# A change to a kernel

A Trainium2 kernel in Tile. Each change is traced through the code before it is run; then its result is given, and at the end why.

## The inputs

From the reference program:

~~~python
D_MODEL = 1024
BATCH = 1
SEQ = 1024
DEPTH = 2
GRID_W = 64
CTX_LEN = 256
N_MIXERS = 2
N_A = (DEPTH + N_MIXERS - 1) // N_MIXERS
N_B = DEPTH // N_MIXERS
LAST_CTX_READER = (DEPTH - 1) - ((DEPTH - 1) % N_MIXERS)
ALPHA = (2 * DEPTH) ** 0.25
BETA = (8 * DEPTH) ** -0.25
GLA_HEADS = 4
GLA_DK = D_MODEL // 2
GLA_DV = D_MODEL
GLA_DK_HEAD = GLA_DK // GLA_HEADS
GLA_DV_HEAD = GLA_DV // GLA_HEADS
GLA_RANK = 16
GLA_GATE_NORM = 16.0
GLA_CHUNK = GRID_W
GLA_Q_SCALE = GLA_DK_HEAD ** -0.5
GLA_CTX_COLS = GLA_DK + GLA_DV + 2 * GLA_RANK
GLA_IN = GLA_CTX_COLS + GLA_DK + GLA_DV
GM_WIDTH = 3 * D_MODEL
GM_GROUPS = 4
GM_CHUNK = 128
GM_ROWS_PER_CHUNK = GM_CHUNK // GRID_W
FFN_HIDDEN = -(-8 * D_MODEL // (3 * 256)) * 256
kernel_name = 'hybrid_gla_gmlp_prefix_dit'
_drawn_inputs = setup_inputs
def setup_inputs(seed: int = 0) -> dict:
    key = jax.random.key(seed)
    ks = jax.random.split(key, 24)
    D = D_MODEL
    def nrm(k, shape, s):
        return jax.random.normal(k, shape, jnp.float32) * s
    return {
        'x': nrm(ks[0], (BATCH, SEQ, D), 1.0),
        'c': nrm(ks[1], (BATCH, D), 1.0),
        'ctx': nrm(ks[2], (BATCH, CTX_LEN, D), 1.0),
        'c_ctx': nrm(ks[3], (D,), 1.0),
        'mod_w': nrm(ks[4], (DEPTH, D, 6 * D), 0.5 * D ** -0.5),
        'mod_b': nrm(ks[5], (DEPTH, 6 * D), 0.02),
        'ln_g': 1.0 + nrm(ks[6], (DEPTH, 2, D), 0.02),
        'ln_b': nrm(ks[7], (DEPTH, 2, D), 0.02),
        'gla_w_in': nrm(ks[8], (N_A, D, GLA_IN), D ** -0.5),
        'gla_w_decay': nrm(ks[9], (N_A, 2, GLA_RANK, GLA_DK), GLA_RANK ** -0.5),
        'gla_b_decay': 1.0 + nrm(ks[10], (N_A, 2, GLA_DK), 0.1),
        'gla_norm_g': 1.0 + nrm(ks[11], (N_A, GLA_DV_HEAD), 0.02),
        'gla_w_out': nrm(ks[12], (N_A, GLA_DV, D), BETA * GLA_DV ** -0.5),
        'gm_w_in': nrm(ks[13], (N_B, D, 2 * GM_WIDTH), D ** -0.5),
        'gm_ln_g': 1.0 + nrm(ks[14], (N_B, GM_WIDTH), 0.02),
        'gm_ln_b': nrm(ks[15], (N_B, GM_WIDTH), 0.02),
        'gm_w_s': nrm(ks[16], (N_B, GM_GROUPS, GM_CHUNK, GM_CHUNK), GM_CHUNK ** -0.5),
        'gm_b_s': 1.0 + nrm(ks[17], (N_B, GM_CHUNK, GM_GROUPS), 0.02),
        'gm_w_out': nrm(ks[18], (N_B, GM_WIDTH, D), BETA * GM_WIDTH ** -0.5),
        'ffn_w_gate': nrm(ks[19], (DEPTH, D, FFN_HIDDEN), D ** -0.5),
        'ffn_w_up': nrm(ks[20], (DEPTH, D, FFN_HIDDEN), D ** -0.5),
        'ffn_w_down': nrm(ks[21], (DEPTH, FFN_HIDDEN, D), BETA * FFN_HIDDEN ** -0.5),
    }
def setup_inputs(seed=0):
    import zlib
    import numpy as np
    out = dict(_drawn_inputs(seed))
    spreads = {}
    factors = {'ctx': 6.738,
     'c_ctx': 8.0,
     'mod_b': 4.215,
     'gla_w_decay': 4.64,
     'gla_b_decay': 8.0,
     'gla_norm_g': 39.487,
     'gm_ln_g': 47.88,
     'gm_ln_b': 50.073,
     'gm_b_s': 51.106}
    for name, (base, spread) in spreads.items():
        noise = np.random.default_rng([zlib.crc32(name.encode()), seed]).standard_normal(out[name].shape)
        drawn = base * np.exp(spread * noise) if base else spread * noise
        out[name] = __import__('jax').numpy.asarray(drawn.astype(out[name].dtype))
    for name, factor in factors.items():
        out[name] = (out[name] * factor).astype(out[name].dtype)
    return out
~~~

## The kernel

This version passes the check below. Parts that the changes do not touch are left out, as marked.

~~~python
import math
from contextlib import ExitStack
import concourse.bass as bass
import concourse.tile as tile
from concourse import mybir
from concourse._compat import with_exitstack
F32 = mybir.dt.float32
F32R = mybir.dt.float32r
U32 = mybir.dt.uint32
NOSYNC = mybir.DependencyInfo(mybir.DependencyClass.NoSync, mybir.DependencyReason.DATA)
AF = mybir.ActivationFunctionType
ALU = mybir.AluOpType
P = 128
D = 1024
NF = D // P
T = 1024
NT = T // P
LC = 256
NH = 4
DKH = 128
DVH = 256
RANK = 16
GATE_NORM = 16.0
CTX_COLS = 512 + 1024 + 32
HID = 2816
NHID = HID // P
GMW = 3072
NGM = GMW // P
GMG = 4
DEPTH = 2
ALPHA = (2 * DEPTH) ** 0.25
Q_SCALE = DKH ** -0.5
LN_EPS = 1e-5
RMS_EPS = 1e-6
FB = 6
NV = (3, 7)
FS = 2
FR = 10
BG = 2
EARLY = 4
# ... lines 41 to 47 stand in the diff
AHEAD = 17
LEAD = 3
LEADV = 2
# ... lines 51 to 57 stand in the diff
    tc: tile.TileContext,
    x, c, ctx_in, c_ctx, mod_w, mod_b, ln_g, ln_b,
    gla_w_in, gla_w_decay, gla_b_decay, gla_norm_g, gla_w_out,
    gm_w_in, gm_ln_g, gm_ln_b, gm_w_s, gm_b_s, gm_w_out,
    ffn_w_gate, ffn_w_up, ffn_w_down,
    cst, tri, msk,
    out,
):
    nc = tc.nc
    V = nc.vector
    S = nc.scalar
    G = nc.gpsimd
    PSUM = bass.MemoryType.PSUM
    DRAM = bass.MemoryType.DRAM
    cp = ctx.enter_context(tc.tile_pool(name="cp", bufs=1))
    rp = ctx.enter_context(tc.tile_pool(name="rp", bufs=6))
    wp = ctx.enter_context(tc.tile_pool(name="wp", bufs=6))
    zp = ctx.enter_context(tc.tile_pool(name="zp", bufs=33))
    sp = ctx.enter_context(tc.tile_pool(name="sp", bufs=8))
# ... lines 77 to 80 left out
    dr = ctx.enter_context(tc.tile_pool(name="dr", bufs=1, space=DRAM))
    cnt = [0]
    def nm(s):
        cnt[0] += 1
        return f"{s}_{cnt[0]}"
    def R(shape=(P, D), dt=F32):
        return rp.tile(list(shape), dt, tag="r", name=nm("raw"))
    def W(shape, dt=F32R):
        return wp.tile(list(shape), dt, tag="w", name=nm("w"))
    def Z(shape=(P, D), dt=F32, name="z"):
        return zp.tile(list(shape), dt, tag="z", name=nm(name))
    def SS(shape=(P, 512), dt=F32, name="s"):
        return sp.tile(list(shape), dt, tag="s", name=nm(name))
    def KK(shape=(P, P), dt=F32, name="k"):
        return kp.tile(list(shape), dt, tag="k", name=nm(name))
    def TT(n=8, name="t"):
        return tpool.tile([P, n], F32, tag="t", name=nm(name))
    def PM(shape=(P, 512)):
        return pm.tile(list(shape), F32, tag="pm", name=nm("pm"))
    def PA(shape=(P, 512)):
        return pa.tile(list(shape), F32, tag="pa", name=nm("pa"))
    def f32(ap):
        return ap.bitcast(F32)
    def sub_lo(lo, src, hi):
        V.tensor_tensor(out=lo, in0=src, in1=f32(hi), op=ALU.subtract)
    def mm3(ps, lhs, rhs, first, last):
        nc.tensor.matmul(ps, lhsT=lhs[0], rhs=rhs[0], start=first, stop=False)
        nc.tensor.matmul(ps, lhsT=lhs[0], rhs=rhs[1], start=False, stop=False)
        nc.tensor.matmul(ps, lhsT=lhs[1], rhs=rhs[0], start=False, stop=last)
    def mmf(ps, lhsT, rhs, first=True, last=True):
        nc.tensor.matmul(ps, lhsT=lhsT, rhs=rhs, start=first, stop=last)
# ... lines 112 to 126 left out
    ps = PA()
# ... lines 128 to 132 left out
    V.tensor_scalar(norm_col, norm_col, -0.5, None, op0=ALU.mult)
    def ada_acc(i, n):
        acc = Z(name="ada")
        brow = R()
        nc.sync.dma_start(brow[0:1, :], mod_b[i:i + 1, n * D:(n + 1) * D])
        for kt in range(NF):
            sc = cols0[:, 2 * kt:2 * kt + 1]
            raw = R()
            nc.sync.dma_start(raw, mod_w[i, kt * P:(kt + 1) * P, n * D:(n + 1) * D])
            if kt == 0:
                V.tensor_scalar(acc, raw, sc, None, op0=ALU.mult)
                V.tensor_tensor(out=acc[0:1, :], in0=acc[0:1, :], in1=brow[0:1, :], op=ALU.add)
            else:
                V.scalar_tensor_tensor(acc, raw, sc, acc, op0=ALU.mult, op1=ALU.add)
            if kt < NF - 1:
                yield
        return acc
    box = {}
    pending = []
    def background(steps):
        for _ in range(steps):
            if not pending:
                return
            try:
                next(pending[0])
            except StopIteration:
                pending.pop(0)
    def ada_col(acc, dst):
        ps = PA()
        for f in range(NF):
            mmf(ps[:, f:f + 1], acc[:, f * P:(f + 1) * P], ones[:, 0:1])
        V.tensor_copy(dst, ps[:, 0:NF])
    def ada_row(key, i, n):
        acc = yield from ada_acc(i, n)
        d = dr.tile([1, D], F32, name="row_" + key)
        for hh in range(2):
            sl = slice(hh * 512, (hh + 1) * 512)
            ps = PA()
            mmf(ps, ones, acc[:, sl])
            row = SS(name="grow")
            S.copy(row[0:1, :], ps[0:1, :])
            nc.sync.dma_start(d[:, sl], row[0:1, :])
        box[key] = d[0, :]
# ... lines 176 to 178 left out
    def next_cols(key, i, s, li, n_sh, n_sc):
        Sc, Bc = col_tile("S" + key), col_tile("B" + key)
# ... lines 181 to 183 left out
        V.tensor_scalar(Sc, Sc, 1.0, None, op0=ALU.add)
        t = TT(name="lb")
        o = 48 + (i * 2 + s) * 8
        V.tensor_tensor(out=t[:, 0:NF], in0=cols1[:, o:o + 8], in1=Sc, op=ALU.mult)
        V.tensor_tensor(out=Bc, in0=Bc, in1=t[:, 0:NF], op=ALU.add)
        V.scalar_tensor_tensor(Sc, Sc, -0.5, cols1[:, 32 + o:40 + o], op0=ALU.mult, op1=ALU.mult)
        box[key] = (Sc, Bc)
# ... lines 191 to 193 left out
    for n in range(2):
        rows, sums = PM(), Z((P, 2, 512), name="ada")
        for kt in range(NF):
            raw = R()
            nc.sync.dma_start(raw, mod_w[0, kt * P:(kt + 1) * P, n * D:(n + 1) * D])
            mmf(rows[0:2, :], cols0[:, 2 * kt:2 * kt + 2], raw[:, 0:512], kt == 0, kt == NF - 1)
            for cond in range(2):
                sc = cols0[:, 2 * kt + cond:2 * kt + cond + 1]
                if kt == 0:
                    V.tensor_scalar(sums[:, cond, :], raw[:, 512:1024], sc, None, op0=ALU.mult)
                else:
                    V.scalar_tensor_tensor(sums[:, cond, :], raw[:, 512:1024], sc, sums[:, cond, :],
                                           op0=ALU.mult, op1=ALU.add)
        mrow = SS(name="mrow")
        S.copy(mrow[0:2, :], rows[0:2, :])
        ps = PA((P, NF, 2))
# ... lines 210 to 213 left out
        for cond in range(2):
            V.tensor_tensor(out=(B0, S0)[n][cond], in0=ps[:, :, cond], in1=cols0[:, 18 + n * 8:26 + n * 8], op=ALU.add)
            if n == 1:
                V.tensor_scalar(S0[cond], S0[cond], 1.0, None, op0=ALU.add)
# ... lines 218 to 223 left out
    ps = PA()
    nc.tensor.transpose(ps[:, 0:112], vec1[0:112, :], ident[0:112, 0:112])
    V.tensor_copy(cols1, ps[:, 0:112])
    def new_a(half):
        return [[Z((P, 2, 512), F32R, "a") for _ in range(4)] for _ in range(2)]
    def make_a(src, Sc, Bc, dst, n):
        w = n * P
        for f in range(NF):
            ps = PA((P, w))
            for t in range(n):
                nc.tensor.transpose(ps[:, t * P:(t + 1) * P], src[t][:, f * P:(f + 1) * P], ident)
            av = SS((P, w), name="av")
            S.activation(av, ps, AF.Identity, scale=Sc[:, f:f + 1], bias=Bc[:, f:f + 1])
            hi, lo = dst(f)
            V.tensor_copy(hi, av)
            V.tensor_tensor(out=lo, in0=av, in1=f32(hi), op=ALU.subtract)
    A = [None, None]
    def a_dst(half):
        return lambda f: (A[half][0][f // 2][:, f % 2, :], A[half][1][f // 2][:, f % 2, :])
# ... lines 243 to 247 left out
    def a_dst2(tp):
        half, o = tp // 2, (tp % 2) * 256
        return lambda f: tuple(A[half][p][f // 2][:, f % 2, o:o + 256] for p in range(2))
    def load2(src, tp):
        ts = []
# ... lines 253 to 271 left out
    def w_col(w, c0):
        raw = R((P, NF, P))
        nc.sync.dma_start(raw, w[:, c0:c0 + P].rearrange("(k p) c -> p k c", p=P))
        hi, lo = W((P, NF, P)), W((P, NF, P))
# ... lines 276 to 278 left out
    def w_blk(w, c0):
        his, los = [], []
        for g in range(2):
# ... lines 282 to 284 left out
            hi, lo = W((P, 4, 256)), W((P, 4, 256))
# ... lines 286 to 290 left out
    def w_down(w, j, grow, after=None, early=False):
        raw = Z(name="wraw") if early else R()
        load = nc.sync.dma_start(raw, w[j * P:(j + 1) * P, :])
        if early:
            queue_after(load, after)
        G.tensor_tensor(out=raw, in0=raw, in1=grow, op=ALU.mult)
        hi, lo = Z(dt=F32R, name="wd"), Z(dt=F32R, name="wd") if early else W((P, D))
        queue_after(S.copy(hi, raw), after)
        sub_lo(lo, raw, hi)
        return hi, lo
    def queue_after(ins, after):
        if after is not None:
            tc.add_manual_dep(ins.ins, after.ins.name, NOSYNC, reason="slot order")
        return ins
# ... lines 305 to 331 left out
    def load_set(name, after):
        pre = S.preload_act_table_set(name)
        tc.add_manual_dep(pre.ins, after.ins.name, NOSYNC, reason="table set")
# ... lines 335 to 339 left out
    raw = R((P, NF, 32))
# ... lines 341 to 349 left out
        V.tensor_tensor(out=dst[64:96, :], in0=ps[64:96, :], in1=f32(dst[64:96, :]), op=ALU.subtract)
# ... lines 351 to 354 left out
    for half in range(2):
        ps = PM()
# ... lines 357 to 374 left out
    raw = R()
# ... lines 376 to 382 left out
    KQ = {}
    def qk_proj(c0, scale, key, half, ctile=None):
        tiles = KQ.setdefault(key, [None] * 4)
        for q in range(2):
            tiles[half * 2 + q] = Z((P, NH, 256), name=key)
        for h in range(NH):
# ... lines 389 to 391 left out
            for q in range(2):
                dst = tiles[half * 2 + q][:, h, :]
                src = ps[:, q * 256:(q + 1) * 256]
# ... lines 395 to 427 left out
    for _ in qk_proj(0, 1.0, "k", 1, kc):
        background(BG)
    ps = PM((P, LC))
    proj_col(ps, wa_v, ac_rhs)
    stack(ASC, ps, LC)
    for _ in v_proj(1, True):
        background(BG)
    def gates(d, stk, o):
        ps = PM()
# ... lines 437 to 439 left out
        after_set(S.activation(u, u, AF.Exp, scale=-1.0), expln)
        S.activation(u, u, AF.Ln, bias=1.0)
        V.scalar_tensor_tensor(u, ps, 0.0, u, op0=ALU.min, op1=ALU.subtract)
        g = Z((P, 2, 512), F32R, "g")
        S.copy(g[:, 0, :], u)
        G.tensor_tensor(out=g[:, 1, :], in0=u, in1=f32(g[:, 0, :]), op=ALU.subtract)
        return g
    def cums(ps, g, h, tmat):
        nc.tensor.matmul(ps, lhsT=g[:, 0, h * P:(h + 1) * P], rhs=tmat, start=True, stop=False)
        nc.tensor.matmul(ps, lhsT=g[:, 1, h * P:(h + 1) * P], rhs=tmat, start=False, stop=True)
# ... lines 450 to 469 left out
    def chain(steps):
        def decay(s):
            s["g"] = gates(s["d"], s["stk"], s["o"])
        def keys(s):
            tmat, s["e0"], s["dl"] = ((TFK, 2, 1), (TBK, 0, 128))[s["d"]]
            E = s["E"] = Z((P, 4, 256), name="E")
            for hp in range(2):
# ... lines 477 to 479 left out
                hs = slice(hp * 2, hp * 2 + 2)
# ... lines 481 to 491 left out
        def state(s):
            old, new, E = s["old"](), Z((P, NH, 256), name="S"), s["E"]
# ... lines 494 to 515 left out
        V.tensor_scalar(v, ss, scale, eps, op0=ALU.mult, op1=ALU.add)
# ... lines 517 to 529 left out
        V.scalar_tensor_tensor(y, w, 3.0, y, op0=ALU.subtract, op1=ALU.mult)
# ... lines 531 to 541 left out
    def stage1(n):
# ... lines 543 to 548 left out
        E = W((P, 8, P), F32)
# ... lines 550 to 555 left out
        V.tensor_tensor(out=Q[:, 1:4:2, :], in0=E[:, 1:4:2, :], in1=kh.to_broadcast([P, 2, P]), op=ALU.mult)
        V.tensor_tensor(out=Q[:, 4:6, :], in0=E[:, 4:6, :], in1=qh.to_broadcast([P, 2, P]), op=ALU.mult)
        G.tensor_tensor(out=Q[:, 6:7, :], in0=E[:, 6:7, :], in1=kh, op=ALU.mult)
# ... lines 559 to 567 left out
        V.tensor_tensor(out=X, in0=px[:, 0, :], in1=diag2, op=ALU.mult)
# ... lines 569 to 593 left out
        S.activation(junk, oh, AF.Square, accum_out=tk["ssq"][:, h:h + 1])
# ... lines 595 to 600 left out
    def row_tile(src, scale, after=None):
        row = Z(name="row")
        if scale == 1.0:
            queue_after(nc.sync.dma_start(row, src.partition_broadcast(P)), after)
            return row
        raw = R()
        nc.sync.dma_start(raw, src.partition_broadcast(P))
        queue_after(S.activation(row, raw, AF.Copy, scale=scale), after)
        return row
    def og_weights(fs, early=False):
        return [w_down(gla_w_out[0], f, box["g1t"], None, early) for f in fs]
    def og_lhs(fs, hl):
        for f in fs:
            hl.append([Z((P, T), F32R, "ogT") for _ in range(2)])
        for half in range(2):
            for f, h in zip(fs, hl):
# ... lines 617 to 619 left out
                sl = slice(half * 512, (half + 1) * 512)
# ... lines 621 to 624 left out
    def og_ops(fs):
        hl = []
        wds = box["wd0"] if fs[0] == 0 else og_weights(fs)
# ... lines 628 to 638 left out
                og["first"], og["steps"] = og_ops(OGB[0])
# ... lines 640 to 658 left out
    done, item = 0, 0
    for work in (qk_proj(CTX_COLS, Q_SCALE, "q", 1), qk_proj(0, 1.0, "k", 0), v_proj(0, False),
                 qk_proj(CTX_COLS, Q_SCALE, "q", 0)):
        for _ in work:
# ... lines 663 to 673 left out
    for _ in fwd:
        pass
    DT0, DT1, MT = PM, PA, PA
    def down_tok(t, lhs, wds):
        res = []
        for ch in range(2):
            ps = (DT0, DT1)[ch]()
            n = len(wds)
            for j in range(n):
                mm3(ps, lhs(j, t), [w[:, ch * 512:(ch + 1) * 512] for w in wds[j]], j == 0, j == n - 1)
            res.append(ps)
        return res
    def add_acc(acc, pss):
        for ch in range(2):
            sl = slice(ch * 512, (ch + 1) * 512)
            V.tensor_tensor(out=acc[:, sl], in0=acc[:, sl], in1=pss[ch], op=ALU.add)
    def stats_tok(acc):
        st = kp.tile([P, 2, 6], F32, tag="st", name=nm("st"))
        for ch in range(2):
            V.bn_stats(out=st[:, ch, :], in_=acc[:, ch * 512:(ch + 1) * 512])
        mv = TT(name="mv")
        V.bn_aggr(out=mv[:, 0:2], in_=st)
        return mv[:, 0:1], rstd(mv[:, 1:2], 1, 1.0, LN_EPS, True)
    TB, KR = {}, {}
    def new_op(name):
        TB[name] = [[Z((P, 2, 512), F32R, "t" + name.lower()) for _ in range(2)] for _ in range(2)]
    def turned(src, f):
        ps = MT()
        for t in range(4):
            nc.tensor.transpose(ps[:, t * P:(t + 1) * P], src[t][:, f * P:(f + 1) * P], ident)
        return ps
    def make_first(src, Sc, Bc):
        for g, name in enumerate(("B11", "B21")):
            new_op(name)
            KR[g] = [Z((P, 2, 512), F32, "kr") for _ in range(2)]
            for f in range(4):
                ff = g * 4 + f
                S.activation(KR[g][f // 2][:, f % 2, :], turned(src, ff), AF.Identity,
                             scale=Sc[:, ff:ff + 1], bias=Bc[:, ff:ff + 1])
                if f % 2:
                    hi, lo = [TB[name][p][f // 2] for p in range(2)]
                    S.copy(hi, KR[g][f // 2])
                    V.tensor_tensor(out=lo, in0=KR[g][f // 2], in1=f32(hi), op=ALU.subtract)
                    yield
    def make_second(src, Sc, Bc):
        for name in ("T1", "T2", "T3", "B22", "T4"):
            TB[name] = [[None] * 2 for _ in range(2)]
        for f in range(4):
            bs = []
            for g in range(2):
                ff = g * 4 + f
                bv = SS(name="bv")
                S.activation(bv, turned(src, ff), AF.Identity, scale=Sc[:, ff:ff + 1], bias=Bc[:, ff:ff + 1])
                bs.append(bv)
            k1, k2 = bs
            o1, o2 = [KR[g][f // 2][:, f % 2, :] for g in range(2)]
            t1, t2, t3 = [SS(name=n) for n in ("ta", "tb", "tc")]
            sub = ALU.subtract
            def split(name, v, e):
                for p in range(2):
                    if f % 2 == 0:
                        TB[name][p][f // 2] = Z((P, 2, 512), F32R, "t" + name.lower())
                hi, lo = [TB[name][p][f // 2][:, f % 2, :] for p in range(2)]
                S.copy(hi, v)
                e.tensor_tensor(out=lo, in0=v, in1=f32(hi), op=sub)
            V.tensor_tensor(out=t1, in0=k1, in1=o1, op=sub)
            V.tensor_tensor(out=t2, in0=k2, in1=t1, op=sub)
            split("T2", t2, V)
            split("T1", t1, V)
            V.tensor_tensor(out=t3, in0=k2, in1=k1, op=sub)
            V.tensor_tensor(out=t2, in0=o2, in1=t2, op=sub)
            split("T3", t3, G)
            split("B22", k2, G)
# ... lines 747 to 755 left out
    def w_ops(first, second, s3, split, lead):
        a11, a12 = first()
        sub, add = ALU.subtract, ALU.add
        yield split(a11)
        if lead:
            yield split(a12)
        a21, a22 = second()
        s3 = s3()
        G.tensor_tensor(out=s3, in0=a11, in1=a21, op=sub)
        V.tensor_tensor(out=a21, in0=a21, in1=a22, op=add)
        V.tensor_tensor(out=a11, in0=a21, in1=a11, op=sub)
        yield split(a11)
        yield split(a21)
        if not lead:
            yield split(a12)
        G.tensor_tensor(out=a12, in0=a12, in1=a11, op=sub)
        yield split(s3)
        yield split(a12)
        yield split(a22)
    slow = []
    def hp():
        return tc.high_priority(30)
    def step():
        if slow:
            slow[0] -= 1
            if slow[0] < 0:
                slow[0] = slow[2] - 1
                if next(slow[1], 1) == 1:
                    slow.clear()
    def run_units(units, lead):
        gens = [u[0](True) for u in units[:lead]] or [units[0][0](False)]
        rs, xss = [{} for _ in units], [{} for _ in units]
        def prod(n, p, op):
            _, product, acc_of, _ = units[n]
            xs, r = xss[n], rs[n]
            new = p[2] not in xs
            if new:
                xs[p[2]] = acc_of(p[2])
            product(xs[p[2]], op, p[1], new)
            step()
            def piece(k):
                r[k] = [SS(name=k) for _ in xs[p[2]]]
                return zip(r[k], xs[p[2]])
            with hp():
                if p is P1:
                    for d, q in piece("p1"):
                        box["p1"] = S.copy(d, q)
                elif p is P6 or p is P7:
                    for (d, q), b in zip(piece("u2" if p is P6 else "u3"), r["p1"]):
                        V.tensor_tensor(out=d, in0=b, in1=q, op=ALU.add)
                elif p is P5:
                    for d, q in piece("e"):
                        S.copy(d, q)
        ops = [next(g) for g in gens]
        yield
        if lead:
            nxt = []
            for n in range(lead):
                prod(n, P1, ops[n])
                nxt.append(next(gens[n]))
            for n in range(lead):
                prod(n, P2, nxt[n])
            ops = []
            yield
        gen = gens[0]
        for n, (_, _, _, use) in enumerate(units):
            follow = None
            if n + 1 < len(units):
                follow = gens[n + 1] if n + 1 < lead else units[n + 1][0](False)
            new = []
            prods = REST if n < lead else PROD
            while len(ops) < len(prods):
                ops.append(next(gen))
            for m, p in enumerate(prods):
                prod(n, p, ops[m])
                if follow is not None and (n + 1 >= lead or m < 5):
                    new.append(next(follow))
            ops, gen = new, follow
            use(xss[n], rs[n])
            yield
    def unit_col(w, c0, use):
        def operands(lead):
            raws = []
            def load():
                for g in range(2):
                    raw = R((P, 4, 256))
                    nc.sync.dma_start(
                        raw, w[g * 512:(g + 1) * 512, c0:c0 + 256].rearrange("(k p) c -> p k c", p=P))
                    raws.append(raw)
                return [raw[:, :, 0:P] for raw in raws]
            return w_ops(load, lambda: [raw[:, :, P:256] for raw in raws], lambda: SS((P, 4, P), name="s3"),
                         split, lead)
        def split(src):
            op = W((P, 2, 4, P))
            S.copy(op[:, 0], src)
            sub_lo(op[:, 1], src, op[:, 0])
            return op
        def product(ps, op, i, first):
            for kt in range(4):
                for n, (a, b) in enumerate(((0, 0), (0, 1), (1, 0))):
                    nc.tensor.matmul(ps[0], lhsT=op[:, a, kt, :], rhs=t_op(i, kt, b),
                                     start=first and kt == 0 and n == 0, stop=kt == 3 and n == 2,
                                     skip_group_check=True)
        return operands, product, lambda x: [(PM, PM, PA)[x]()], use
    def half(t, w):
        return t[:, w * 512:(w + 1) * 512]
    def act_blocks(func, ga, gb, xs, r):
        S.activation(half(ga, 0), xs[0][0], func)
        V.tensor_tensor(out=half(gb, 0), in0=r["p1"][0], in1=xs[1][0], op=ALU.add)
        last = G.tensor_tensor(out=half(gb, 1), in0=r["u3"][0], in1=r["e"][0], op=ALU.add)
        V.tensor_tensor(out=half(ga, 1), in0=r["u2"][0], in1=xs[2][0], op=ALU.add)
        S.activation(half(ga, 1), half(ga, 1), func)
        S.activation(gb, gb, func)
        return last
    def mul_blocks(ga, gb, xs, r):
        def mul(e, dst, in1):
            e.tensor_tensor(out=dst, in0=dst, in1=in1, op=ALU.mult)
        mul(V, half(ga, 0), xs[0][0])
        for k, x, g, w in (("p1", 1, gb, 0), ("u2", 2, ga, 1)):
            t = r[k][0]
            V.tensor_tensor(out=t, in0=t, in1=xs[x][0], op=ALU.add)
            mul(V, half(g, w), t)
# ... lines 878 to 886 stand in the diff
            mean, y = stats_tok(a)
            if t in NV:
                V.tensor_scalar(a, a, mean, y, op0=ALU.subtract, op1=ALU.mult)
                return
            my = TT(name="my")[:, 0:1]
            V.scalar_tensor_tensor(my, mean, -1.0, y, op0=ALU.mult, op1=ALU.mult)
            S.activation(a, a, AF.Identity, scale=y, bias=my)
        def finish(half):
            ts = range(half * 4, half * 4 + 4)
            yield from (make_first, make_second)[half]([acc[t] for t in ts], *box[key])
            for t in ts:
                nc.sync.dma_start(xn_d[t * P:(t + 1) * P, :], acc[t])
        return norm, finish
    def finish_out(after):
        grow, brow = row_tile(ln_g[1, 1], -0.5, after), row_tile(ln_b[1, 1], 1.0, after)
        def norm(a, t):
            mean, y = stats_tok(a)
            cuts = 2 if t == NT - 1 else 1
            for n in range(cuts):
                w = D // cuts
                sl = slice(n * w, (n + 1) * w)
                V.scalar_tensor_tensor(a[:, sl], a[:, sl], mean, grow[:, sl], op0=ALU.subtract, op1=ALU.mult)
                V.scalar_tensor_tensor(a[:, sl], a[:, sl], y, brow[:, sl], op0=ALU.mult, op1=ALU.add)
                nc.sync.dma_start(out[0, t * P:(t + 1) * P, sl], a[:, sl])
        return norm, lambda half: iter(())
    def last_block(run, js, finish, units):
        run(js, range(4), True)
        first = finish(0)
        for n, t in enumerate(range(4, NT)):
            next(first, None)
            if n == 0:
                next(units, None)
            run(js, [t], True)
        for _ in first:
            pass
        second = finish(1)
        slow.extend([DELAY, second, GAP])
        next(units, None)
        slow.clear()
        for _ in second:
            pass
        for _ in units:
            pass
    def residual(i, s, xn_d):
        def start(after):
            grow = row_tile(ln_g[i, s], -0.5 * ALPHA, after)
            for t in range(NT):
                acc[t] = Z(name="acc")
                queue_after(nc.sync.dma_start(acc[t], xn_d[t * P:(t + 1) * P, :]), after)
                V.tensor_tensor(out=acc[t], in0=acc[t], in1=grow, op=ALU.mult)
# ... lines 937 to 988 stand in the diff
        lhs, wds, first = ops
        for t in ts:
            pss = down_tok(t, lhs, wds)
            if first:
                xt = R()
                nc.sync.dma_start(xt, x[0, t * P:(t + 1) * P, :])
                acc[t] = Z(name="acc")
                for ch in range(2):
                    sl = slice(ch * 512, (ch + 1) * 512)
                    V.scalar_tensor_tensor(acc[t][:, sl], xt[:, sl], ALPHA, pss[ch], op0=ALU.mult, op1=ALU.add)
            else:
                add_acc(acc[t], pss)
            if last:
                norm(acc[t], t)
    def ffn_units(i, h_d, steps):
        tiles = {}
        def gate(u):
            def use(xs, r):
                tiles[u] = [Z(name="gate"), Z(name="gate")]
                box["last"] = act_blocks(AF.Silu, *tiles[u], xs, r)
            return unit_col(ffn_w_gate[i], u * 256, use)
# ... lines 1010 to 1024 stand in the diff
        pass
    op = og["first"]
    for fs in OGB[1:]:
        nxt, steps = og_ops(fs)
        for t in range(NT):
            og_run(op, [t])
            for _ in range(2 * (t + 1) * len(fs) // NT - 2 * t * len(fs) // NT):
                next(steps)
        op = nxt
    pending += later[EARLY:]
    last_block(og_run, op, finish, ffn_units(0, h0_d, FBG))
# ... lines 1036 to 1042 stand in the diff
        def load(g, o):
            raw = R((P, 4, 256))
            nc.sync.dma_start(raw, w[g * 512:(g + 1) * 512, c0 + o:c0 + o + 256].rearrange("(k p) c -> p k c", p=P))
            return raw
        def operands(lead):
            return w_ops(lambda: [load(0, 0), load(1, 0)], lambda: [load(0, 256), load(1, 256)],
                         lambda: Z((P, 4, 256), name="s3"), split, lead)
        def split(src):
            hi, lo = W((P, 4, 256)), W((P, 4, 256))
            S.copy(hi, src)
            sub_lo(lo, src, hi)
            return hi, lo
        def product(ps, op, i, first):
            for h in range(2):
                for q in range(2):
                    o, t = ps[h][:, q * 256:(q + 1) * 256], h * 2 + q
                    for kt in range(4):
                        for n, (a, b) in enumerate(((0, 0), (0, 1), (1, 0))):
                            nc.tensor.matmul(o, lhsT=t_op(i, kt, b)[:, t * P:(t + 1) * P], rhs=op[a][:, kt, :],
                                             start=first and q == 0 and kt == 0 and n == 0, stop=kt == 3 and n == 2,
                                             skip_group_check=True)
        def use(xs, r):
            for n in range(2):
                for w_ in range(2):
                    vt = Z((P, 2, 2, 256), name="gv")
                    q3 = lambda t: t.rearrange("p (s c) -> p s c", s=2)
                    if w_ == 0:
                        S.activation(vt[:, :, 0, :], q3(xs[0][n]), AF.Gelu)
                        V.tensor_tensor(out=vt[:, :, 1, :], in0=q3(r["p1"][n]), in1=q3(xs[1][n]), op=ALU.add)
                        S.activation(vt[:, :, 1, :], vt[:, :, 1, :], AF.Gelu)
                    else:
                        V.tensor_tensor(out=vt[:, :, 0, :], in0=q3(r["u2"][n]), in1=q3(xs[2][n]), op=ALU.add)
                        G.tensor_tensor(out=vt[:, :, 1, :], in0=q3(r["u3"][n]), in1=q3(r["e"][n]), op=ALU.add)
# ... lines 1076 to 1079 left out
                    nc.sync.dma_start(
                        gv_d[t0 * P:(t0 + 2) * P, c0 - GMW:c0 - GMW + 512].rearrange("(q p) c -> p q c", p=P),
# ... lines 1082 to 1085 left out
        x1 = PA if vb == 0 else PM
        return operands, product, lambda x: [(PM, x1, PA)[x]() for _ in range(2)], use
    mv = cp.tile([P, NT, 2], F32, name="gmv")
    gr = cp.tile([P, 2, NT], F32, name="grs")
    bs_col = cp.tile([P, GMG], F32, name="bs_col")
    nc.sync.dma_start(bs_col, gm_b_s[0])
    per_g = NGM // GMG
    gm, vhs = {}, {}
    def v_stats():
        for t in range(NT):
            V.bn_aggr(out=mv[:, t, :], in_=gst[:, t])
        V.tensor_scalar(gr[:, 0, :], rstd(mv[:, :, 1], NT, 1.0, LN_EPS, True), -0.5, None, op0=ALU.mult)
        V.scalar_tensor_tensor(gr[:, 1, :], mv[:, :, 0], -1.0, gr[:, 0, :], op0=ALU.mult, op1=ALU.mult)
    def spatial_load(g):
        raw = gm[g] = KK(name="gw")
        nc.sync.dma_start(raw, gm_w_s[0, g])
    def spatial_turn(g):
        ps = PA((P, P))
# ... lines 1104 to 1106 left out
        V.tensor_scalar(dg, ident, bs_col[:, g:g + 1], None, op0=ALU.mult)
        gm[g] = [wT, dg]
    def spatial_rows(g):
        wT, dg = gm[g]
        ps = PA((P, 2, P))
        mmf(ps[:, 0, :], ones, wT)
        mmf(ps[:, 1, :], ones, dg)
        rows = [KK(name="rows") for _ in range(2)]
        for q in range(2):
            V.tensor_copy(rows[q], ps[:, q, :])
        gm[g] = [wT] + rows
    def v_load(ct):
        vh = vhs[ct] = Z((P, NT, P))
        nc.sync.dma_start(vh, gv_d[:, ct * P:(ct + 1) * P].rearrange("(t p) c -> p t c", p=P))
    def v_norm(ct):
        vh = vhs[ct]
        for t in range(NT):
            S.activation(vh[:, t, :], vh[:, t, :], AF.Identity, scale=gr[:, 0, t:t + 1], bias=gr[:, 1, t:t + 1])
    def ready(u, g):
        if g is not None:
            spatial_turn(g)
        v_norm(2 * u)
        yield
        if g is not None:
# ... lines 1131 to 1139 stand in the diff
        bias = KK(name="bias")
        V.scalar_tensor_tensor(bias, rs, cols1[:, 24 + ct:25 + ct], rb,
                               op0=ALU.mult, op1=ALU.add)
        for half in range(2):
            pv = PA((P, 4, P))
            for q in range(4):
                mmf(pv[:, q, :], vh[:, half * 4 + q, :], wT)
            s = SS((P, 4, P), name="sv")
            V.scalar_tensor_tensor(s, pv, cols1[:, ct:ct + 1],
                                   bias.unsqueeze(1).to_broadcast([P, 4, P]), op0=ALU.mult, op1=ALU.add)
            sl = slice(half * 512, (half + 1) * 512)
            G.tensor_tensor(out=gu[:, sl], in0=gu[:, sl], in1=s.rearrange("p a c -> p (a c)"), op=ALU.mult)
    def v_next(u):
        if u == GMW // 256:
            return
        g = 2 * u // per_g if u == 0 else (2 * u + 2) // per_g
        g = g if g not in gm and g < GMG else None
        v_load(2 * u)
        v_load(2 * u + 1)
        if g is not None:
            spatial_load(g)
        slow.extend([VDEL, ready(u, g), 2])
    def unit_u(u):
        def use(xs, r):
            ga, gb = Z(name="gu"), Z(name="gu")
# ... lines 1165 to 1178 stand in the diff
        'gla_b_decay', 'gla_norm_g', 'gla_w_out', 'gm_w_in', 'gm_ln_g', 'gm_ln_b', 'gm_w_s', 'gm_b_s',
        'gm_w_out', 'ffn_w_gate', 'ffn_w_up', 'ffn_w_down']
_OUTS = [((1, T, D), 'float32')]
def _consts():
    import numpy as np
    i = np.arange(P)
    eye = np.eye(P, dtype=np.float32)
    cst = np.concatenate([eye, 1.0 + eye, np.ones((P, P), np.float32)], 1).astype(np.float32)
    j, k = i[:, None], i[None, :]
    m = P // 2
    def f(a):
        return a.astype(np.float32) / np.float32(GATE_NORM)
    t1f, t4f = f(j <= k), f(j > k)
    t2f = t1f - f(j <= m - 1)
    t1b, t4b = f(j >= k), f(j < k)
    t2b = t1b - f(j >= m)
    tri = np.concatenate([t2f, -t2f, t1f, t4f, t4b, t1b, t2b, -t2b], 1).astype(np.float32)
    msk = (j > k).astype(np.uint32)
    return {"cst": cst, "tri": tri, "msk": msk}
def kernel(**inputs):
# ... lines 1199 to 1207 left out
    for name, a in given.items():
        a = _np.ascontiguousarray(a)
        arrays[f"in_{name}_dram"] = a
        args.append(nc.dram_tensor(f"in_{name}_dram", a.shape, _mybir.dt.from_np(a.dtype), kind="ExternalInput").ap())
    for i, (shape, dtype) in enumerate(_OUTS):
        dt = _mybir.dt.from_np(_np.dtype(dtype))
        args.append(nc.dram_tensor(f"out_{i}_dram", shape, dt, kind="ExternalOutput").ap())
# ... lines 1215 to 1218 left out
~~~

## The check

Each version is built for the chip and then run in the instruction-level simulator with its race detector on. The run must end, and the outputs must be finite and agree with the reference within bounds. A version can fail by a data race, a semaphore race, a deadlock, NaN or inf, wrong values, a read of memory that it has not written, or a refusal by the build. The simulator fills memory that was never written with NaN and refuses most reads of bytes that still belong to an earlier tile. Tile gives a tile its slot at its first write; tiles of one tag take their slots in the order in which the code first writes them, while other ready work may be reordered; a deadlock over slots is found when the kernel is built.

## Change 1, to the kernel above

~~~diff
--- before.py
+++ after.py
@@ -41,7 +41,6 @@
 BGR = 2
 FBG = 2
 VDEL = 2
-OPEN = 1
 LATE = 2
 LATES = (2, 0)
 LEADF = 2
@@ -51,7 +50,8 @@
 GAP = 1
 DELAY = 2
 OGB = [[0, 1], [2, 3], [4, 5, 6, 7]]
-SIZES = {"g2": [3] * 5 + [2, 5], "g3": [3] * 5 + [2, 2, 5], "g4": [3] * 5 + [2, 5]}
+TAIL = 3
+AHD = 2
 @with_exitstack
 def backbone(
     ctx: ExitStack,
@@ -878,9 +878,19 @@
         t = r["u3"][0]
         G.tensor_tensor(out=t, in0=t, in1=r["e"][0], op=ALU.add)
         mul(G, half(gb, 1), t)
-    def store_rows(dst, c0, ga, gb):
-        nc.sync.dma_start(dst[c0:c0 + P, :], ga)
-        nc.sync.dma_start(dst[c0 + P:c0 + 2 * P, :], gb)
+    def store_hidden(dst, u, ga, gb):
+        (a11, a21), (a12, a22) = [[half(t, w) for w in range(2)] for t in (ga, gb)]
+        s3, z = SS(name="hs3"), Z(name="hs")
+        s2, s4 = half(z, 0), half(z, 1)
+        rows = dst[u * P:(u + 1) * P]
+        nc.sync.dma_start(rows[:, 2:4].rearrange("p a c -> p (a c)"), gb)
+        G.tensor_tensor(out=s3, in0=a11, in1=a21, op=ALU.subtract)
+        nc.sync.dma_start(rows[:, 6], s3)
+        G.tensor_tensor(out=a21, in0=a21, in1=a22, op=ALU.add)
+        nc.sync.dma_start(rows[:, 0:2].rearrange("p a c -> p (a c)"), ga)
+        V.tensor_tensor(out=s2, in0=a21, in1=a11, op=ALU.subtract)
+        V.tensor_tensor(out=s4, in0=a12, in1=s2, op=ALU.subtract)
+        nc.sync.dma_start(rows[:, 4:6].rearrange("p a c -> p (a c)"), z)
     acc = [None] * NT
     def finish_next(i, s, key, xn_d, after):
         def norm(a, t):
@@ -937,52 +947,163 @@
             brow = row_tile(ln_b[i, s], ALPHA, after)
             return lambda t: G.tensor_tensor(out=acc[t], in0=acc[t], in1=brow, op=ALU.add)
         return start
-    def out_product(n, hidden, w_out, gate, fin, after, start, units):
-        grow, wds = box.pop("opened", None) or (row_tile(box[gate], 1.0, after), {})
-        hT = {}
-        def prep(js):
-            for j in js:
-                if j not in wds:
-                    wds[j] = w_down(w_out, j, grow, after=after)
-                hT[j] = hidden(j, after, js is blocks[-1])
-        def run(js, ts, last=False):
-            def lhs(jj, t):
-                r = hT[js[jj]]
-                if len(r) == 2:
-                    return [r[p][:, t * P:(t + 1) * P] for p in range(2)]
-                return [r[2][t // 4][:, p, t % 4 * P:(t % 4 + 1) * P] for p in range(2)]
-            for t in ts:
-                add_acc(acc[t], down_tok(t, lhs, [wds[j] for j in js]))
-                if last:
-                    norm(acc[t], t)
-        sizes = SIZES[gate]
-        blocks = [list(range(sum(sizes[:b]), sum(sizes[:b + 1]))) for b in range(len(sizes))]
-        prep(blocks[0])
+    def out_product(n, h_d, w_out, gate, fin, after, start, units):
+        sub, add, mul = ALU.subtract, ALU.add, ALU.mult
+        nd = (n + 1) // 2
+        raw, box2 = {}, {}
+        def pairs(d):
+            return min(2, n - 2 * d)
+        def w_load(k, c, d):
+            m = pairs(d)
+            t = raw[k, c, d] = Z((P, 2, 512), name="wq")
+            src = w_out[d * 512:d * 512 + m * 256, c * 512:(c + 1) * 512]
+            queue_after(nc.sync.dma_start(t[:, 0:m], src.rearrange("(s h p) c -> h p s c", h=2, p=P)[k]), after)
+        def get(k, c, d):
+            return raw[k, c, d][:, 0:pairs(d)]
+        def comb(e, k, c, a, b, op, d):
+            e.tensor_tensor(out=get(k, c, d), in0=get(*a, d), in1=get(*b, d), op=op)
+        def right(p, d):
+            if p == 1:
+                w_load(0, 0, d)
+                return get(0, 0, d)
+            if p == 2:
+                w_load(1, 0, d)
+                return get(1, 0, d)
+            if p == 5:
+                w_load(0, 1, d)
+                comb(G, 0, 0, (0, 1), (0, 0), sub, d)
+                return get(0, 0, d)
+            if p == 6:
+                w_load(1, 1, d)
+                comb(G, 0, 0, (1, 1), (0, 0), sub, d)
+                return get(0, 0, d)
+            if p == 3:
+                return get(1, 1, d)
+            if p == 7:
+                return get(0, 1, d)
+            return get(1, 0, d)
+        def behind(p, d):
+            if p == 6:
+                comb(G, 1, 0, (1, 0), (0, 0), sub, d)
+            if p == 3:
+                comb(G, 0, 1, (1, 1), (0, 1), sub, d)
+        LEFT = {1: 0, 2: 2, 5: 1, 6: 4, 3: 5, 7: 6, 4: 3}
+        def prep(p, d):
+            m = pairs(d)
+            tail = p == 4 and d >= nd - TAIL
+            lo_a = R((P, 2, 512), F32R)
+            av = lo_a[:, 0:m]
+            src = h_d[d * 256:d * 256 + m * P, LEFT[p]].rearrange("(s p) c -> p s c", p=P)
+            nc.sync.dma_start(av, src.bitcast(F32R))
+            hi_a = (Z if tail else W)((P, 2, 512), F32R)
+            S.copy(hi_a[:, 0:m], f32(av))
+            V.tensor_tensor(out=av, in0=f32(av), in1=f32(hi_a[:, 0:m]), op=sub)
+            bv = right(p, d)
+            hi_b, lo_b = W((P, 2, 512), F32R), (Z if tail else W)((P, 2, 512), F32R)
+            S.copy(hi_b[:, 0:m], bv)
+            sub_lo(lo_b[:, 0:m], bv, hi_b[:, 0:m])
+            behind(p, d)
+            return (hi_a, lo_a), (hi_b, lo_b)
+        todo = [(p, d) for p in (1, 2, 5, 6, 3, 7, 4) for d in range(nd)]
+        ops = []
+        def operands(k):
+            while len(ops) <= min(k + AHD, len(todo) - 1):
+                ops.append(prep(*todo[len(ops)]))
+            return ops[k]
+        def tile_mm(ps, op, d, t, first):
+            (ha, la), (hb, lb) = op
+            m = pairs(d)
+            for s in range(m):
+                c = slice(t * P, (t + 1) * P)
+                for i, (a, b) in enumerate(((ha, hb), (ha, lb), (la, hb))):
+                    nc.tensor.matmul(ps, lhsT=a[:, s, c], rhs=b[:, s, :], start=first and s == 0 and i == 0,
+                                     stop=s == m - 1 and i == 2, skip_group_check=True)
+        banks = {}
+        def product(p, x, among=None, done=None, tail=0):
+            new = x not in banks
+            if new:
+                banks[x] = [(PM, PM, PA)[x]() for _ in range(4)]
+            k0 = todo.index((p, 0))
+            for d in range(nd - tail):
+                op = operands(k0 + d)
+                for t in range(4):
+                    tile_mm(banks[x][t], op, d, t, new and d == 0)
+                    if d == nd - 1:
+                        done(t, banks[x][t])
+                if among is not None:
+                    next(among, None)
+            if tail:
+                last = [operands(k0 + d) for d in range(nd - tail, nd)]
+                for t in range(4):
+                    for d, op in zip(range(nd - tail, nd), last):
+                        tile_mm(banks[x][t], op, d, t, False)
+                    done(t, banks[x][t])
+        grow = row_tile(box[gate], 1.0, after)
+        g1, g2 = half(grow, 0), half(grow, 1)
+        pz = [Z((P, 2, 512), name="p1") for _ in range(2)]
+        p1 = [pz[t // 2][:, t % 2, :] for t in range(4)]
+        w, u2 = {}, {}
+        def add_to(e, t, c, v):
+            a = half(acc[t], c)
+            e.tensor_tensor(out=a, in0=a, in1=v, op=add)
+        def tt(e, o, a, b, op):
+            e.tensor_tensor(out=o, in0=a, in1=b, op=op)
+        def done1(t, ps):
+            queue_after(S.copy(p1[t], ps), after)
+        def done2(t, ps):
+            c = SS(name="c11")
+            tt(V, c, ps, g1, mul)
+            add_to(G, t, 0, c)
+        def done5(t, ps):
+            w[t] = SS(name="w")
+            tt(V, w[t], p1[t], ps, add)
+        def done6(t, ps):
+            if t % 2 == 0:
+                u2[t] = Z((P, 2, 512), name="u2")
+                u2[t + 1] = u2[t][:, 1, :]
+                u2[t] = u2[t][:, 0, :]
+            tt(V, u2[t], p1[t], ps, add)
+        def done3(t, ps):
+            tt(V, u2[t], u2[t], ps, add)
+            tt(V, u2[t], u2[t], g2, mul)
+            add_to(V, t, 1, u2[t])
+            norm(acc[t], t)
+            c = SS(name="c21")
+            tt(G, c, p1[t], g1, mul)
+            add_to(G, 4 + t, 0, c)
+        def done7(t, ps):
+            tt(V, w[t], w[t], ps, add)
+            tt(G, w[t], w[t], g2, mul)
+            add_to(G, 4 + t, 1, w[t])
+        def done4(t, ps):
+            c = SS(name="c21")
+            tt(V, c, ps, g1, mul)
+            add_to(V, 4 + t, 0, c)
+            norm(acc[4 + t], 4 + t)
+        product(1, 0, done=done1)
         offset = start(after)
         norm, finish = fin(after)
-        for b in range(len(blocks) - 1):
-            prep(blocks[b + 1])
-            run(blocks[b], range(NT))
-            if b < 2:
-                for t in range(b * 4, b * 4 + 4):
-                    offset(t)
-        last_block(run, blocks[-1], finish, units)
-    def loaded(src):
-        def hidden(j, after, apart):
-            raw = R()
-            nc.sync.dma_start(raw, src[j * P:(j + 1) * P, :])
-            if apart:
-                hs = [Z((P, 2, 512), F32R, "hT") for _ in range(2)]
-                for h in range(2):
-                    sl = raw[:, h * 512:(h + 1) * 512]
-                    queue_after(S.copy(hs[h][:, 0], sl), after)
-                    sub_lo(hs[h][:, 1], sl, hs[h][:, 0])
-                return None, None, hs
-            hi, lo = [Z((P, T), F32R, "hT") for _ in range(2)]
-            queue_after(S.copy(hi, raw), after)
-            sub_lo(lo, raw, hi)
-            return hi, lo
-        return hidden
+        product(2, 0, done=done2)
+        banks.pop(0)
+        for t in range(NT):
+            offset(t)
+        product(5, 2, done=done5)
+        product(6, 1, done=done6)
+        product(3, 2, done=done3)
+        first = finish(0)
+        product(7, 1, first, done7)
+        for _ in first:
+            pass
+        next(units, None)
+        product(4, 1, None, done4, TAIL)
+        second = finish(1)
+        slow.extend([DELAY, second, GAP])
+        next(units, None)
+        slow.clear()
+        for _ in second:
+            pass
+        for _ in units:
+            pass
     xn1 = dr.tile([T, D], F32, name="xn1")
     norm, finish = finish_next(0, 0, "SB1", xn1, box["F"])
     def og_run(ops, ts, last=False):
@@ -1010,15 +1131,15 @@
         def up(u):
             def use(xs, r):
                 mul_blocks(*tiles[u], xs, r)
-                store_rows(h_d, u * 256, *tiles[u])
+                store_hidden(h_d, u, *tiles[u])
                 background(steps)
             return unit_col(ffn_w_up[i], u * 256, use)
         return run_units([k(u) for u in range(HID // 256) for k in (gate, up)], LEAD)
     def ffn_down(i, h_d, key, ln, xn_d, fin, units):
-        out_product(NHID, loaded(h_d), ffn_w_down[i], key, fin, box["last"],
+        out_product(NHID // 2, h_d, ffn_w_down[i], key, fin, box["p1"],
                     residual(*ln, xn_d), units)
-    h0_d = dr.tile([HID, T], F32, name="h0_d")
-    h1_d = dr.tile([HID, T], F32, name="h1_d")
+    h0_d = dr.tile([HID // 2, 7, 512], F32, name="h0_d")
+    h1_d = dr.tile([HID // 2, 7, 512], F32, name="h1_d")
     xn2 = dr.tile([T, D], F32, name="xn2")
     xn3 = dr.tile([T, D], F32, name="xn3")
     for _ in og["steps"]:
@@ -1036,7 +1157,7 @@
     background(99)
     gw_in = gm_w_in[0]
     gv_d = dr.tile([T, GMW], F32, name="gv_d")
-    gu_d = dr.tile([GMW, T], F32, name="gu_d")
+    gu_d = dr.tile([GMW // 2, 7, 512], F32, name="gu_d")
     NVB = GMW // 512
     gst = cp.tile([P, NT, NVB, 6], F32, name="gst")
     def unit_tok(w, c0, vb):
@@ -1131,9 +1252,6 @@
             spatial_rows(g)
         v_norm(2 * u + 1)
         yield
-        if u == GMW // 256 - 1:
-            grow = row_tile(box["g3"], 1.0)
-            box["opened"] = grow, {j: w_down(gm_w_out[0], j, grow) for j in range(OPEN)}
     def v_mix(ct, gu):
         wT, rs, rb = gm[ct // per_g]
         vh = vhs.pop(ct)
@@ -1165,14 +1283,14 @@
             box["last"] = act_blocks(AF.Gelu, ga, gb, xs, r)
             v_mix(2 * u, ga)
             v_mix(2 * u + 1, gb)
-            store_rows(gu_d, u * 256, ga, gb)
+            store_hidden(gu_d, u, ga, gb)
             v_next(u + 1)
         return unit_col(gw_in, u * 256, use)
     def gm_units():
         return run_units([unit_tok(gw_in, GMW + vb * 512, vb) for vb in range(NVB)]
                          + [unit_u(u) for u in range(GMW // 256)], LEADV)
     ffn_down(0, h0_d, "g2", (0, 0), xn1, lambda after: finish_next(0, 1, "SB2", xn2, after), gm_units())
-    out_product(NGM, loaded(gu_d), gm_w_out[0], "g3", lambda after: finish_next(1, 0, "SB3", xn3, after),
+    out_product(NGM // 2, gu_d, gm_w_out[0], "g3", lambda after: finish_next(1, 0, "SB3", xn3, after),
                 box["p1"], residual(0, 1, xn2), ffn_units(1, h1_d, 0))
     ffn_down(1, h1_d, "g4", (1, 0), xn3, finish_out, iter(()))
 _INS = ['x', 'c', 'ctx', 'c_ctx', 'mod_w', 'mod_b', 'ln_g', 'ln_b', 'gla_w_in', 'gla_w_decay',
~~~

### Trace

1. The hunks, in order.
   - Constants: `OPEN` and `SIZES` go, `TAIL = 3` and `AHD = 2` arrive.
   - `store_rows` becomes `store_hidden`: seven 512-wide pieces per hidden pair, with one "s" tile, one "z" tile and five DMAs.
   - `out_product` is rewritten: seven products over tags "z", "r", "w", "s", "pm", "pa". `loaded` and the call to `last_block` go, and the end of `last_block` is inlined.
   - `ffn_down` passes `NHID // 2` and `box["p1"]`. `h0_d`, `h1_d` and `gu_d` become `[rows/2, 7, 512]`.
   - The early opening in `ready` goes, and `unit_u` and the `gm` call follow the new signature.

2. Is the stored left side right? `ga` gives a11 and a21, `gb` gives a12 and a22. Pieces 2 and 3 are a12 and a22, piece 6 is a11-a21. After `a21 = a21+a22`, pieces 0 and 1 are a11 and S1. Pieces 4 and 5 are S2 = S1-a11 and S4 = a12-S2. The subtraction into s3 reads a21 before the in-place add, a tracked WAR. `LEFT = {1: 0, 2: 2, 5: 1, 6: 4, 3: 5, 7: 6, 4: 3}` matches these seven.

3. Is the right side right? p=5 turns (0,0) into B12-B11 = T1. p=6 makes it B22-T1 = T2, and `behind` makes (1,0) = B21-T2 = -T4. p=3 takes B22 and leaves (0,1) = B22-B12 = T3. p=7 takes T3 and p=4 takes -T4. Bank 0 holds P1, then P1+P2 = C11. Then `w` = P1+P5, `u2` = P1+P6, and bank 2 = P5+P3 completes C12. Bank 1 = P6+P7 completes C22 with `w`. Bank 1 with -P4, plus P1, gives C21. The algebra closes.

4. Row indices: `w_out` row d*512+s*256+h*128+p pairs with `h_d` row d*256+s*128+p. For n = 11, nd = 6 and d = 5 has one pair, ending at row 2816. For n = 12, all six have two. In bounds.

5. PSUM: `first = new and d == 0`, so a bank's start flag is set once. The second product on a bank accumulates on bits already set, the accumulation rule in the Trainium skill's PSUM page. Each tile fills a 2 KiB bank. P6 on bank 1 (4 "pm") runs while bank 2 (4 "pa") is held from P5 to P3, so 8 banks are needed. PSUM has 8, so this code can only work with four slots in each of the two tags (the pool lines are left out). All `G.` calls take SBUF operands only.

6. Tag "z" (33), worst case `finish_out`: acc 8, grow 1, pz 2, two output rows, 18 raw quarters and two `u2` tiles make 33. (0,0,d) is freed by `behind(6, d)` as (1,1,d) comes in. It fits exactly; the residual rows are dead by then.

7. Tags "r" (6) and "w" (6) in steady state: each `prep` takes one "r" (`lo_a`) and three "w" (`hi_a`, `hi_b`, `lo_b`). Preparation ahead waits for matmuls of earlier steps, which wait on nothing later. This closes while only `prep` takes these slots.

8. Who else takes them inside the product sequence? The new code has
   `next(units, None)`
   `product(4, 1, None, done4, TAIL)`.
   In P7, `operands(k)` prepares up to k+2, so its last trip (d = 5) has prepared (4,0) and (4,1). (4,2), (4,3), (4,4) and (4,5) are prepared inside `product(4, ...)`, after the units have started in code order.

9. What does the first `next(units)` do in `ffn_down(0)`? `gens` has LEADV = 2 `unit_tok` generators, and `ops = [next(g) for g in gens]` runs each to its first `yield split(a11)`. Each calls `load(0, 0)` and `load(1, 0)`, two "r" tiles, and `split` takes two "w" tiles. So 4 "r" and 4 "w" are taken.

10. When do those 4 "w" return? Their readers are the P1 matmuls, issued by `prod(n, P1, ops[n])` on the second `next(units)`. They write new tiles from `(PM, x1, PA)[x]()` with x = 0, two "pm" per unit, four in all. All four "pm" slots hold `banks[1]` until `done4` reads them. So P1 cannot run before `done4`.

11. What does `done4` need? All of P4, with (4,2). That needs 3 "w" (d = 2 is not in the tail, since nd-TAIL = 3). After (4,0) and (4,1) are consumed, 6-4 = 2 "w" remain. `hi_a` and `hi_b` fit, but `lo_b` waits for a unit's "w", which waits for P1, which waits for `done4`, which waits for (4,2). The cycle closes.

12. Could reordering break it? Slots of one tag are first written in code order, so the units' four "w" come before (4,2)'s three. Nothing else frees a "w": those of (4,0) and (4,1) are already counted as returned.

13. Is "r" independently stuck? Each unit keeps both raws: a12 for a later `split(a12)`, a11 for `s3` and the update of a11. That is 4 held. The tail runs t outside d, so `lo_a` of (4,3), (4,4) and (4,5) live together: 4+3 = 7 against 6. The later splits write "w" tiles ordered behind (4,2), so this ring closes too.

14. The `gm` call is worse. Its units are `ffn_units` with LEAD = 3, two raws each, so all 6 "r" are held before `lo_a` of (4,2). The old code called `next(units, None)` only once the last block's operands were prepared, so no such allocation followed.

15. Other places: `TB` writes by `make_first` precede P1 and P2 as before. `box["p1"]` is set by the last unit's P1 copy, before every instruction queued after it. The new DRAM reads follow the stores through tracked tiles. No other fault found.

16. Weighing: the arithmetic, indices and PSUM flags hold. The slot cycle at `next(units, None)` before `product(4, ...)` in the first `ffn_down` is certain on every schedule, in "w" and again in "r". The forecast is a deadlock found when the kernel is built, before any value is computed.

Verdict before the run: it deadlocks (chance of passing: 6 in 100).

### Result

The version was refused by the build.

~~~text
ValueError: only gpsimd can initiate dmas that cast (dtypes that differ, or float32r to float32r), but attempted to cast in_=AP(tensor=Tile(name='h0_d_5650', shape=VecI64([1408, 7, 512]), dtype=dt.float32r, base_partition=0, manual_sbuf_range=None, manual_base_name=None, donated_from=None), offset=0, ap=[[3584, 128], [458752, 2], [1, 512]], const_val=None, runtime_checks=(), dep_tracking_offset=None) to out=AP(tensor=Tile(name='raw_1719_9694', shape=VecI64([128, 2, 512]), dtype=dt.float32r, base_partition=0, manual_sbuf_range=None, manual_base_name=None, donated_from=None), offset=0, ap=[[1024, 128], [512, 2], [1, 512]], const_val=None, runtime_checks=(), dep_tracking_offset=None)
  line 1083, in out_product: product(1, 0, done=done1)
  line 1028, in product: op = operands(k0 + d)
  line 1011, in operands: ops.append(prep(*todo[len(ops)]))
  line 997, in prep: nc.sync.dma_start(av, src.bitcast(F32R))
~~~

## Trying a fix

The message refuses `nc.sync.dma_start(av, src.bitcast(F32R))`: source `h0_d_5650` ([1408, 7, 512], steps 3584 and 458752) and destination `raw_1719_9694` are both viewed as float32r, which counts as a cast, and only gpsimd may start one. The change's `prep` set it off, reached from `product(1, 0, done=done1)`. The load must be plain float32 and the remainder still rounded to float32r. A float32 "r" tile plus a separate `lo_a`, as `w_down` splits, supplies both; a gpsimd DMA would keep the cast. The other new loads, in `w_load`, are float32 already. Trace steps 8 to 13 name a second stop behind this one: units' slots precede (4,2). Calling `operands(len(todo) - 1)` before `next(units, None)` puts every P4 operand first.

~~~diff
--- before.py
+++ after.py
@@ -992,11 +992,10 @@
             m = pairs(d)
             tail = p == 4 and d >= nd - TAIL
-            lo_a = R((P, 2, 512), F32R)
-            av = lo_a[:, 0:m]
+            av, lo_a = R((P, 2, 512))[:, 0:m], R((P, 2, 512), F32R)
             src = h_d[d * 256:d * 256 + m * P, LEFT[p]].rearrange("(s p) c -> p s c", p=P)
-            nc.sync.dma_start(av, src.bitcast(F32R))
+            nc.sync.dma_start(av, src)
             hi_a = (Z if tail else W)((P, 2, 512), F32R)
-            S.copy(hi_a[:, 0:m], f32(av))
-            V.tensor_tensor(out=av, in0=f32(av), in1=f32(hi_a[:, 0:m]), op=sub)
+            S.copy(hi_a[:, 0:m], av)
+            sub_lo(lo_a[:, 0:m], av, hi_a[:, 0:m])
             bv = right(p, d)
             hi_b, lo_b = W((P, 2, 512), F32R), (Z if tail else W)((P, 2, 512), F32R)
@@ -1095,4 +1094,5 @@
         for _ in first:
             pass
+        operands(len(todo) - 1)
         next(units, None)
         product(4, 1, None, done4, TAIL)
~~~

Both ends of the load are float32, so no cast remains. Each `prep` now takes two "r", one freed after the split; three live remainders and one raw fit in six. The three tail steps hold three "r" and three "w", and the units' slots wait only for P4 matmuls, which wait for no unit. The remaining risk is tag "z", at 33 of 33 by the trace's count, and a later fault unseen behind this refusal; a pass is somewhat more likely than not. Chance of passing: 62 in 100.

The patched version passed the check.

The run confirms that the refusal is gone and that no deadlock remains; the patched version was not run on a chip. The patch cures the fault and keeps the change. Each `prep` now takes a second "r" slot, and the units' first slots come after every P4 operand's in code order. The "pm" count behind the deadlock is inferred from a left-out line. Neither the `operands(len(todo) - 1)` line nor the load's new form was tested alone.

## Why change 1 failed

The Trainium skill's DMA page has the rule: a cast during DMA belongs to the GpSimd queue, and a float32r destination always casts, because a float32r source is read as float32. Two float32r labels therefore do not make a plain copy.

Before the change, `loaded` read the stored rows into a float32 tile from `R()`, and `S.copy` and `sub_lo` wrote the float32r halves on the engines.

On a chip. The build refuses this version, so no program exists and nothing reaches a chip.

The trace in hindsight. Steps 4 and 7 pass by the failing line. Of that load, step 4 checked only the row indices, and step 7 only counted the "r" slot of `lo_a`. Step 5 tested operand legality for `G.` calls alone. The trace never asked whether a DMA between equal dtypes can count as a cast. The printed `F32R` on both sides and `nc.sync`, set beside the DMA page's cast row, gave the answer before the run.

Step 15's "No other fault found" is false, and step 16 and the verdict forecast a deadlock where the build refuses a DMA. Step 1 also miscounts: `store_hidden` issues four DMAs, not five; this has no part in the failure.

The cycle of steps 8 to 14 would be found in scheduling, after this refusal. No run tested it, and it partly rests on slot counts inferred for "pm". The patched version does not have it, because every operand of product 4 is prepared before `next(units, None)` lets the units take "r" and "w" slots.

To carry over. When a change loads straight into a float32r tile, check each new `dma_start` for its issuing queue and both dtypes: a float32r destination counts as a cast even from a float32r view, and only GpSimd may issue it.
